# A change to a kernel

A Trainium2 kernel in Tile for eight cores. Each change is traced through the code before it is run; then its result is given, and at the end why.

## The inputs

From the reference program:

~~~python
D_MODEL = 1024
BATCH = 1
SEQ = 2048
DEPTH = 1
CHUNK = 64
Q_BLOCK = 128
A_HEADS = 4
A_DH = D_MODEL // 16
B_HEADS = 8
B_DH = D_MODEL // 16
IDX_HEADS = 16
IDX_DH = 64
TOPK_MAX = 256
D_FF = 4 * D_MODEL
EPS = 1e-6
D_MIX = A_HEADS * 2 * A_DH + B_HEADS * B_DH
IN_SIZES = (A_HEADS * 2 * A_DH, A_HEADS * 2 * A_DH, A_HEADS * 2 * A_DH,
            B_HEADS * B_DH, B_DH, B_DH,
            IDX_HEADS * IDX_DH, IDX_DH, IDX_HEADS)
N_IN = sum(IN_SIZES)
kernel_name = "hybrid_diffattn_dsa_adaln_block"
_drawn_inputs = setup_float32
def setup_float32(seed: int = 0) -> dict:
    key = jax.random.key(0)
    ks = jax.random.split(key, 16)
    nrm = jax.random.normal
    f32 = jnp.float32
    return {
        "x": nrm(ks[0], (BATCH, SEQ, D_MODEL), f32),
        "c": nrm(ks[1], (BATCH, D_MODEL), f32),
        "norm1_g": 1.0 + 0.02 * nrm(ks[2], (DEPTH, D_MODEL), f32),
        "norm2_g": 1.0 + 0.02 * nrm(ks[3], (DEPTH, D_MODEL), f32),
        "w_ada": nrm(ks[4], (DEPTH, D_MODEL, 6 * D_MODEL), f32) * D_MODEL ** -0.5,
        "b_ada": 0.02 * nrm(ks[5], (DEPTH, 6 * D_MODEL), f32),
        "w_in": nrm(ks[6], (DEPTH, D_MODEL, N_IN), f32) * D_MODEL ** -0.5,
        "lam_q1": 0.1 * nrm(ks[7], (DEPTH, A_DH), f32),
        "lam_k1": 0.1 * nrm(ks[8], (DEPTH, A_DH), f32),
        "lam_q2": 0.1 * nrm(ks[9], (DEPTH, A_DH), f32),
        "lam_k2": 0.1 * nrm(ks[10], (DEPTH, A_DH), f32),
        "subln_g": 1.0 + 0.02 * nrm(ks[11], (DEPTH, 2 * A_DH), f32),
        "w_out": nrm(ks[12], (DEPTH, D_MIX, D_MODEL), f32) * D_MIX ** -0.5,
        "w_ff1": nrm(ks[13], (DEPTH, D_MODEL, D_FF), f32) * D_MODEL ** -0.5,
        "w_ff2": nrm(ks[14], (DEPTH, D_FF, D_MODEL), f32) * D_FF ** -0.5,
        "final_g": 1.0 + 0.02 * nrm(ks[15], (D_MODEL,), f32),
    }
def setup_float32(seed=0):
    import zlib
    import numpy as np
    out = dict(_drawn_inputs(seed))
    spreads = {}
    factors = {'norm2_g': 10.555,
     'lam_q1': 37.576,
     'lam_k1': 59.432,
     'lam_q2': 33.307,
     'lam_k2': 53.107,
     'subln_g': 7.725,
     'final_g': 7.947}
    for name, (base, spread) in spreads.items():
        noise = np.random.default_rng([zlib.crc32(name.encode()), seed]).standard_normal(out[name].shape)
        drawn = base * np.exp(spread * noise) if base else spread * noise
        out[name] = __import__('jax').numpy.asarray(drawn.astype(out[name].dtype))
    for name, factor in factors.items():
        out[name] = (out[name] * factor).astype(out[name].dtype)
    return out
def setup_inputs():
    return {k: jnp.asarray(v).astype(jnp.bfloat16) for k, v in setup_float32(0).items()}
~~~

## The kernel

This version passes the check below. Parts that the changes do not touch are left out, as marked.

~~~python
import numpy as np
import ml_dtypes
from statistics import NormalDist
import concourse.bass as bass
from concourse import mybir
F32 = mybir.dt.float32
BF = mybir.dt.bfloat16
F16 = mybir.dt.float16
OP = mybir.AluOpType
AF = mybir.ActivationFunctionType
NEG = -1.0e17
BIGM = float(2 ** 40)
TOPK = 256
EPS = 1e-6
ROUNDS = 5
def input_shard_spec():
    ax = ("core_a", "core_b", "hbm")
    return {"w_ada": (None, None, ax), "b_ada": (None, ax)}
def _tables():
    nd = NormalDist()
    bf = ml_dtypes.bfloat16
    i64 = np.arange(64)
# ... lines 23 to 25 left out
    nm = np.zeros((8, 128, 2, 512), np.float32)
    pt = np.zeros((8, 128, 16), np.float32)
# ... lines 28 to 34 left out
        rel = k[None, :] - pid * 64 - i64[:, None]
# ... lines 36 to 64 left out
    cf = np.concatenate([eye, m8,
                         np.tile(np.arange(1, 17, dtype=np.float32), (128, 1))], 1).astype(np.float32)
    e16 = (np.arange(16)[:, None] == lane[None] % 16).astype(np.float16)
    return dict(qaug=qaug, cm=cm.astype(bf), nm=nm.astype(bf), pt=pt, kaug=kaug, cb=cb, cf=cf, e16=e16)
def kernel(tc, ins, outs):
    nc = tc.nc
    G8 = [list(range(8))]
    T = {k: nc.inline_tensor(v, name="ct_" + k) for k, v in _tables().items()}
    x, out = ins["x"], outs[0]
    w_in, w_out, w_ff1, w_ff2 = ins["w_in"], ins["w_out"], ins["w_ff1"], ins["w_ff2"]
    KB = 1024
    vg = nc.dram_tensor("vg", [8, 128, 2 * 581], BF)
    with tc.sbuf_pool(name="big", bufs=1) as big, tc.sbuf_pool(name="cst", bufs=1) as cst, \
            tc.sbuf_pool(name="rot", bufs=3) as rot, \
            tc.psum_pool(name="ps", bufs=1) as ps:
        R_A, R_B, R_C, R_D, R_E = 0, 64 * KB, 128 * KB, 144 * KB, 175 * KB
        def bt(shape, dt, off, name, bufs=1):
            return big.tile(shape, dt, name=name, tag=name, offset=off, bufs=bufs)
        def p3(shape, dt, name):
            return ps.tile(shape, dt, name=name, tag="s3", bufs=3, offset=0)
        def p2(shape, dt, name):
            return ps.tile(shape, dt, name=name, tag="s2", bufs=2, offset=0)
        def pmi(shape, dt, name):
            return ps.tile(shape, dt, name=name, tag="m", bufs=1, offset=14336)
        def pac(shape, dt, name):
            return ps.tile(shape, dt, name=name, tag="a", bufs=1, offset=12288)
        def pa3(name):
            return ps.tile([128, 3, 512], F32, name=name, tag="a3", bufs=1, offset=8192)
        def after(inst, dep):
            tc.add_manual_dep(inst.ins, dep.ins.name,
                              mybir.DependencyInfo(mybir.DependencyClass.Sync, mybir.DependencyReason.DATA), reason="order")
# ... lines 96 to 100 left out
        rows = cst.tile([31, 128], BF, name="rows")
# ... lines 102 to 110 left out
        cb = cst.tile([128, 1280], BF, name="cb")
        nc.scalar.dma_start(out=cb[:], in_=T["cb"][:])
        cf = cst.tile([128, 152], F32, name="cf")
# ... lines 114 to 117 left out
        idf, m8, i16 = cf[:, 0:128], cf[:, 128:136], cf[:, 136:152]
        pt = cst.tile([128, 16], F32, name="pt")
        e16 = cst.tile([16, 128], F16, name="e16")
        cm = cst.tile([128, 512], BF, name="cm")
        w = bt([128, 8, 3280], BF, R_A, "w")
        def wload(c0, c1):
            return nc.sync.dma_start(out=w[:, :, c0:c1], in_=w_in[0, :, c0:c1].rearrange("(a p) e -> p a e", p=128))
        AQ, AK, AV, BQ, BK, BV, IQ, IK, IW = 0, 512, 1024, 1536, 2048, 2112, 2176, 3200, 3264
# ... lines 126 to 129 left out
        nm = cst.tile([128, 2, 512], BF, name="nm")
        nc.sync.dma_start(out=nm[:], in_=T["nm"][bass.ds(pid, 1), :, :, :].rearrange("a p e k -> (a p) e k"))
        wload(IQ + 512, IQ + 1024)
        ss = cst.tile([128, 2], F32, name="ss")
# ... lines 134 to 136 left out
        mh = cst.tile([128, 8], F32, name="mh")
        nc.gpsimd.memset(mh[:], -0.5)
        rs = cst.tile([128, 2], F32, name="rs")
# ... lines 140 to 142 left out
        onesf = cst.tile([128, 128], F32, name="onesf")
# ... lines 144 to 148 left out
        rbc = cst.tile([128, 256], F32, name="rbc")
# ... lines 150 to 164 left out
        rT = cst.tile([128, 31], F32, name="rT")
        nc.vector.tensor_copy(out=rT[:], in_=pr[:, 0:31])
        ce = cst.tile([128, 8], F32, name="ce")
        nc.scalar.activation(out=ce[:], in_=rT[:, 0:8], func=AF.Exp, scale=-1.0)
        nc.vector.tensor_scalar(out=ce[:], in0=ce[:], scalar1=1.0, scalar2=None, op0=OP.add)
        nc.vector.reciprocal(out=ce[:], in_=ce[:])
        cond = cst.tile([128, 8], F16, name="cond")
# ... lines 172 to 177 left out
        mloc = cst.tile([128, 6], F32, name="mloc")
        nc.vector.tensor_tensor(out=mloc[:], in0=pmod[:, 0:6], in1=rT[:, 24:30], op=OP.add)
        mods = cst.tile([128, 8, 6], F32, name="mods")
        def gather(dst, src, pat=None):
            with tc.collective(replica_groups=G8, shared_outs=[dst], sems=1) as cc:
                pat = pat or ("R p f -> S R p f" if dst.space == bass.MemoryType.DRAM else "R p f -> S p R f")
                inc = cc.remote_dma_broadcast_einops(dst, src, remote_sem=cc.sems[0], repeat=pat)
                cc.wait_inc(cc.sems[0], inc, acquire=[dst])
        gather(mods[:], mloc[:])
        mod = mods[:].rearrange("p r c -> p (r c)")
        sh1, g1m, sh2, g2m = mod[:, 0:8], mod[:, 16:24], mod[:, 24:32], mod[:, 40:48]
        A1 = cst.tile([128, 8], F32, name="A1")
        A2 = cst.tile([128, 8], F32, name="A2")
        iA1 = nc.vector.scalar_tensor_tensor(out=A1[:], in0=mod[:, 8:16], scalar=1.0, in1=rT[:, 8:16], op0=OP.add, op1=OP.mult)
        nc.vector.scalar_tensor_tensor(out=A2[:], in0=mod[:, 32:40], scalar=1.0, in1=rT[:, 16:24], op0=OP.add, op1=OP.mult)
        lw = [wload(AK, AK + 512), wload(BK, BK + 128), wload(AV, AV + 512), wload(AQ, AQ + 512), wload(BQ, BQ + 512)]
        for i_ in lw:
# ... lines 195 to 200 left out
        lv = cst.tile([128, 2, 64], F32, name="lv")
        lvb = cst.tile([128, 4, 64], BF, name="lvb")
# ... lines 203 to 205 left out
        for dc in range(8):
            if dc % 3 == 2:
                nc.scalar.activation(out=hT[:, dc, :], in_=t1[:, dc, :], func=AF.Identity, scale=A1[:, dc:dc + 1], bias=sh1[:, dc:dc + 1])
            else:
                nc.vector.tensor_scalar(out=hT[:, dc, :], in0=t1[:, dc, :], scalar1=A1[:, dc:dc + 1], scalar2=sh1[:, dc:dc + 1],
                                        op0=OP.mult, op1=OP.add)
        def projT(dst, c0, m):
            for dc in range(8):
                nc.tensor.matmul(dst, lhsT=w[:, dc, c0:c0 + m], rhs=hT[:, dc, :], start=(dc == 0), stop=(dc == 7))
        pk = pmi([128, 512], F32, "pk")
        projT(pk[0:64, 0:256], IK, 64)
        ikl = cst.tile([128, 256], F16, name="ikl")
        nc.scalar.copy(out=ikl[0:64, :], in_=pk[0:64, 0:256])
        nc.vector.tensor_copy(out=ikl[64:128, :], in_=pk[0:64, 0:256])
        kgi = bt([128, 8, 256], F16, R_D + 8 * KB, "kgi")
        gather(kgi[:], ikl[:])
        iqx = bt([128, 4, 4, 8, 16], F16, R_D + 12 * KB, "iqx")
# ... lines 223 to 239 left out
        iwT = cst.tile([16, 256], F16, name="iwT")
        nc.vector.tensor_copy(out=iwT[:], in_=pw[0:16, 0:256])
        nc.tensor.matmul(pw[:, 256:512], lhsT=e16[:], rhs=iwT[:], start=True, stop=True)
        wblk = cst.tile([128, 8, 128], F16, name="wblk")
        nc.gpsimd.memset(wblk[:], 0.0)
        wv = wblk[:]
        for r in range(4):
            nc.vector.tensor_tensor(out=wblk[:, :, r * 40:r * 40 + 8],
                                    in0=pw[:, 256:512].rearrange("p (g r c) -> p g r c", g=8, r=4)[:, :, r, :],
                                    in1=m8.unsqueeze(1).to_broadcast([128, 8, 8]), op=OP.mult)
        O_16 = R_A + 52480
        sc = [bt([128, 1024], F32, R_C, "sc0"), bt([128, 2048], F32, R_C + 4096, "sc1")]
        s16 = [bt([128, 1024], F16, O_16, "s160"), bt([128, 2048], F16, O_16 + 2048, "s161")]
        cnt_e = [0]
        for t in range(2):
            gm = (2 * t + 1) * 512
            nc.gpsimd.memset(sc[t][0:64, gm:gm + 512], NEG)
            nc.gpsimd.memset(s16[t][0:64, gm:gm + 512], -60000.0)
            for g in range(2 * t + 2):
                acc = pac([128, 512], F32, "acc")
                jjs = [0, 1] if g <= 2 * t else [1]
                for u in range(4):
                    rels = []
                    for jj in jjs:
                        j = 2 * t + jj
                        S = p3([128, 2, 512], F32, "S")
                        for sf in range(2):
                            nc.tensor.matmul(S[:, sf, :], lhsT=iqx[sf * 64:sf * 64 + 64, j, u, :, :].rearrange("p q h -> p (q h)"),
                                             rhs=kgi[sf * 64:sf * 64 + 64, :, g * 64:g * 64 + 64], start=True, stop=True)
                        rel = bt([128, 2, 512], F16, R_E, "rel", 4)
                        if cnt_e[0] % 9 < 5:
                            nc.scalar.activation(out=rel[:], in_=S[:], func=AF.Relu)
                        else:
                            nc.vector.tensor_scalar(out=rel[:], in0=S[:], scalar1=0.0, scalar2=None, op0=OP.max)
                        cnt_e[0] += 1
                        rels.append((j, rel))
                    for j, rel in rels:
                        for sf in range(2):
                            ct = (j % 2) * 2 + sf
                            Gi = j * 8 + sf * 4 + u
                            lw = wblk[:, Gi // 4, (Gi % 4) * 32:(Gi % 4) * 32 + 32]
                            nc.tensor.matmul(acc[ct * 32:ct * 32 + 32, :], lhsT=lw, rhs=rel[:, sf, :],
                                             start=(u == 0), stop=(u == 3), tile_position=(0, ct * 32))
                dst = sc[t][:, g * 512:g * 512 + 512]
                if g < 2 * t:
                    nc.scalar.copy(out=dst, in_=acc[:])
                    nc.gpsimd.tensor_copy(out=s16[t][:, g * 512:g * 512 + 512], in_=dst)
                elif g == 2 * t:
                    nc.vector.tensor_tensor(out=dst, in0=acc[:], in1=nm[:, 0, :], op=OP.add)
                    nc.gpsimd.tensor_scalar(out=s16[t][:, g * 512:g * 512 + 512], in0=dst, scalar1=-60000.0, scalar2=None, op0=OP.max)
                else:
                    dst = dst[64:128, :]
                    nc.vector.tensor_tensor(out=dst, in0=acc[64:128, :], in1=nm[64:128, 1, :], op=OP.add)
                    nc.gpsimd.tensor_scalar(out=s16[t][64:128, g * 512:g * 512 + 512], in0=dst, scalar1=-60000.0, scalar2=None, op0=OP.max)
        kloc = bt([64, 9, 256], F16, R_D + 16 * KB, "kloc")
        for mq in range(2):
            pk2 = pmi([128, 512], F32, "pk2")
# ... lines 297 to 303 left out
        projT(pb[0:64, 0:256], BK, 64)
        nc.scalar.copy(out=kloc[:, 8, :], in_=pb[0:64, 0:256])
        for m0, m1 in ((0, 4), (4, 9)):
            gather(kg[0:64, m0:m1, :].rearrange("p m (j r i) -> p (m j) r i", j=4, r=8),
                   kloc[:, m0:m1, :].rearrange("p m (j i) -> p (m j) i", j=4), "R p a i -> S p a R i")
        vloc = bt([128, 2, 581], BF, R_D + 16 * KB + 4608, "vloc")
        nc.gpsimd.memset(vloc[:], 1.0)
        for t in range(2):
            pv = pmi([128, 512], F32, "pv")
            for dc in range(8):
                nc.tensor.matmul(pv[:], lhsT=hT[:, dc, t * 128:t * 128 + 128], rhs=w[:, dc, AV:AV + 512], start=(dc == 0), stop=(dc == 7))
            nc.scalar.copy(out=vloc[:, t, 0:516].rearrange("p (h v) -> p h v", h=4)[:, :, 0:128],
                           in_=pv[:].rearrange("p (h v) -> p h v", h=4))
            pv2 = pmi([128, 512], F32, "pv2")
# ... lines 318 to 327 left out
        for base, m0 in ((AQ, 0), (BQ, 8)):
            for mq in range(2):
# ... lines 330 to 332 left out
                v = pq2[:].rearrange("p (m q) -> p m q", m=2)
                dq_ = qa[0:64, m0 + 4 * mq:m0 + 4 * mq + 4, :].rearrange("p (m i) q -> p m i q", m=2)
                nc.scalar.mul(out=dq_[:, :, 0, :], in_=v[0:64], mul=0.125)
                nc.vector.tensor_scalar(out=dq_[:, :, 1, :], in0=v[64:128], scalar1=0.125, scalar2=None, op0=OP.mult)
        tc.no_sync_barrier()
        def st(name, n=2, dt=F32):
            return cst.tile([128, n], dt, name=name)
        mv = [st("mv0"), st("mv1")]
        bs0, bs1 = st("bs0", 6), st("bs1", 12)
        nc.vector.bn_stats(out=bs0[:], in_=sc[0][:, 0:256])
        nc.vector.bn_aggr(out=mv[0][:], in_=bs0[:])
        for g in range(2):
            nc.vector.bn_stats(out=bs1[:, g * 6:g * 6 + 6], in_=sc[1][:, g * 512:g * 512 + 512])
        nc.vector.bn_aggr(out=mv[1][:], in_=bs1[:])
        ph = st("ph")
        nc.gpsimd.memset(ph[:], 0.5)
        sig, glo, ghi, gg = st("sig"), st("glo"), st("ghi"), st("gg")
        tcur, cntp, d_, tmp, rc, nd_ = st("tcur"), [st("cnta"), st("cntb")], st("d_"), st("tmpk"), st("rc"), st("nd_")
        step = st("step")
        for t in range(2):
            nc.vector.tensor_scalar(out=sig[:, t:t + 1], in0=mv[t][:, 1:2], scalar1=1e-20, scalar2=None, op0=OP.add)
        nc.gpsimd.tensor_tensor(out=sig[:], in0=sig[:], in1=ph[:], op=OP.pow)
        nc.vector.tensor_tensor(out=gg[:], in0=sig[:], in1=pt[:, 4:6], op=OP.mult)
        nc.vector.tensor_scalar(out=glo[:], in0=gg[:], scalar1=0.25, scalar2=None, op0=OP.mult)
        nc.vector.tensor_scalar(out=ghi[:], in0=gg[:], scalar1=4.0, scalar2=None, op0=OP.mult)
        nc.vector.tensor_tensor(out=tcur[:], in0=sig[:], in1=pt[:, 2:4], op=OP.mult)
        for t in range(2):
            nc.vector.tensor_tensor(out=tcur[:, t:t + 1], in0=tcur[:, t:t + 1], in1=mv[t][:, 0:1], op=OP.add)
        junk = bt([128, 2048], F16, R_C + 12288, "junk")
        for rd in range(ROUNDS):
            c, cp = cntp[rd % 2], cntp[1 - rd % 2]
            for t in range(2):
                nc.vector.tensor_scalar(out=junk[:, 0:1024 * (t + 1)], in0=s16[t][:], scalar1=tcur[:, t:t + 1], scalar2=0.0,
                                        op0=OP.is_gt, op1=OP.add, accum_out=c[:, t:t + 1])
            nc.vector.tensor_scalar(out=d_[:], in0=c[:], scalar1=-247.5, scalar2=None, op0=OP.add)
            if rd > 0:
                nc.vector.scalar_tensor_tensor(out=tmp[:], in0=c[:], scalar=0.001, in1=cp[:], op0=OP.add, op1=OP.subtract)
                nc.vector.reciprocal(out=rc[:], in_=tmp[:])
                nc.vector.scalar_tensor_tensor(out=gg[:], in0=rc[:], scalar=-1.0, in1=step[:], op0=OP.mult, op1=OP.mult)
                nc.vector.tensor_tensor(out=gg[:], in0=gg[:], in1=glo[:], op=OP.max)
                nc.vector.tensor_tensor(out=gg[:], in0=gg[:], in1=ghi[:], op=OP.min)
            nc.vector.tensor_tensor(out=nd_[:], in0=d_[:], in1=d_[:], op=OP.mult)
            nc.vector.scalar_tensor_tensor(out=tmp[:], in0=nd_[:], scalar=30.0, in1=d_[:], op0=OP.is_gt, op1=OP.mult)
            nc.vector.tensor_tensor(out=step[:], in0=tmp[:], in1=gg[:], op=OP.mult)
            nc.vector.tensor_tensor(out=tcur[:], in0=tcur[:], in1=step[:], op=OP.add)
        rk, bb, vv, m16 = st("rk"), st("bb"), st("vv"), st("m16", 16)
        selT = bt([128, 16, 256], BF, R_D + 8 * KB, "selT")
        zt = bt([128, 2048], F32, R_A + 52480, "zt")
        oh = st("oh", 16)
        sel = [bt([128, 1024], BF, R_D + 16 * KB, "sel0"), bt([128, 2048], BF, R_D + 18 * KB, "sel1")]
        nc.vector.tensor_tensor(out=bb[:], in0=tcur[:], in1=sig[:], op=OP.subtract)
        for t in range(2):
            n = 1024 * (t + 1)
            nc.vector.tensor_scalar(out=junk[:, 0:n], in0=sc[t][:], scalar1=tcur[:, t:t + 1], scalar2=0.0,
                                    op0=OP.is_le, op1=OP.add, accum_out=rk[:, t:t + 1])
            nc.vector.tensor_scalar(out=rk[:, t:t + 1], in0=rk[:, t:t + 1], scalar1=float(TOPK - n), scalar2=None, op0=OP.add)
            nc.vector.scalar_tensor_tensor(out=zt[:, 0:n], in0=sc[t][:], scalar=bb[:, t:t + 1], in1=junk[:, 0:n],
                                           op0=OP.subtract, op1=OP.mult)
            nc.vector.max(out=m16[:, 0:8], in_=zt[:, 0:n])
            nc.vector.match_replace(out=zt[:, 0:n], in_to_replace=m16[:, 0:8], in_values=zt[:, 0:n], imm_value=0.0)
            nc.vector.max(out=m16[:, 8:16], in_=zt[:, 0:n])
            nc.vector.scalar_tensor_tensor(out=oh[:], in0=i16, scalar=rk[:, t:t + 1], in1=m16[:], op0=OP.is_equal, op1=OP.mult,
                                           accum_out=vv[:, t:t + 1])
            nc.vector.tensor_scalar(out=vv[:, t:t + 1], in0=vv[:, t:t + 1], scalar1=pt[:, 6 + t:7 + t], scalar2=pt[:, 8 + t:9 + t],
                                    op0=OP.mult, op1=OP.add)
            nc.vector.tensor_scalar(out=bb[:, t:t + 1], in0=bb[:, t:t + 1], scalar1=pt[:, 6 + t:7 + t], scalar2=None, op0=OP.mult)
            nc.vector.tensor_scalar(out=sel[t][:], in0=sc[t][:], scalar1=bb[:, t:t + 1], scalar2=vv[:, t:t + 1],
                                    op0=OP.subtract, op1=OP.is_ge)
        for n in range(2):
            nc.vector.tensor_tensor(out=lv[:, n, :], in0=lvb[:, 2 * n, :], in1=lvb[:, 2 * n + 1, :], op=OP.mult)
        lam = st("lam")
        nc.vector.reduce_sum(out=lam[:], in_=lv[:, 0:2, :], axis=mybir.AxisListType.X)
        nc.scalar.activation(out=lam[:], in_=lam[:], func=AF.Exp)
        nlam = st("nlam", 1)
        nc.vector.scalar_tensor_tensor(out=nlam[:], in0=lam[:, 0:1], scalar=-1.0, in1=lam[:, 1:2], op0=OP.mult, op1=OP.add)
        nc.vector.tensor_scalar(out=nlam[:], in0=nlam[:], scalar1=-0.2, scalar2=None, op0=OP.add)
        lsc, lis, le2 = st("lsc", 1), st("lis", 1), st("le2", 1)
        nc.vector.tensor_scalar(out=lsc[:], in0=nlam[:], scalar1=-1.0, scalar2=1.0, op0=OP.mult, op1=OP.max)
        nc.vector.tensor_tensor(out=lsc[:], in0=lsc[:], in1=nlam[:], op=OP.max)
        nc.vector.reciprocal(out=lis[:], in_=lsc[:])
        nc.vector.tensor_tensor(out=nlam[:], in0=nlam[:], in1=lis[:], op=OP.mult)
        nc.vector.tensor_scalar(out=le2[:], in0=lis[:], scalar1=lis[:], scalar2=EPS, op0=OP.mult, op1=OP.mult)
        nc.vector.tensor_scalar(out=le2[:], in0=le2[:], scalar1=1e-30, scalar2=None, op0=OP.max)
        def kap(b, m):
            return kg[:, m, b * 128:b * 128 + 128]
        def cmap(b):
            return cm[:, (b % 4) * 128:(b % 4) * 128 + 128]
        UNITS = [[0], [1], [2], [3], [4], [5], [6], [7], [8, 9], [10, 11], [12, 13, 14, 15]]
        oA = bt([128, 2, 4, 128], F32, R_D + 23 * KB, "oA")
        ssq = st("ssq", 8)
        sq2 = st("sq2", 128)
        for hp in range(2):
            a3 = pa3("accA")
            accs = [a3[:, k, :] for k in range(3)]
            def areg(n, lo=0):
                return accs[n // 3][lo:128, (n % 3) * 129:(n % 3) * 129 + 129]
            for un in UNITS:
                j0 = un[0] // 4
                nq = 256 - 64 * j0
                S = p2([128, 2, 512], F32, "S")
# ... lines 433 to 452 left out
                P = bt([128, 1024], BF, R_E + 8 * KB, "P", 4)
                nc.scalar.activation(out=P[:, 0:2 * per].rearrange("p (e q) -> p e q", e=2), in_=S[:, :, 0:per], func=AF.Exp)
                for bi, b in enumerate(un):
                    for hh in range(2):
                        h = 2 * hp + hh
                        for i in range(2):
                            f = (bi * 4 + hh * 2 + i) * nq - 64 * j0
                            for t in range(2):
                                q0, q1 = max(64 * j0, 128 * t), 128 * t + 128
                                if q1 <= q0:
                                    continue
                                n = (hh * 2 + i) * 2 + t
                                nc.tensor.matmul(areg(n, q0 - 128 * t), lhsT=P[:, f + q0:f + q1], rhs=vt[:, b, h * 129:h * 129 + 129],
                                                 start=(b == 0 and n % 3 == 0), stop=(b == 8 * t + 7), skip_group_check=True)
            rl = rot.tile([128, 8], F32, name="rl", tag="rl", bufs=2)
            for n in range(8):
                nc.vector.reciprocal(out=rl[:, n:n + 1], in_=areg(n)[:, 128:129])
            rlv = rl[:].rearrange("p (h i t) -> p h i t", h=2, i=2)
            nc.vector.tensor_scalar(out=rlv[:, :, 0, :], in0=rlv[:, :, 0, :], scalar1=lis[:], scalar2=None, op0=OP.mult)
            nc.vector.tensor_scalar(out=rlv[:, :, 1, :], in0=rlv[:, :, 1, :], scalar1=nlam[:], scalar2=None, op0=OP.mult)
            for hh in range(2):
                for t in range(2):
                    n1, n2 = hh * 4 + t, hh * 4 + 2 + t
                    tm = rot.tile([128, 128], F32, name="tm", tag="tm", bufs=2)
                    nc.vector.tensor_scalar(out=tm[:], in0=areg(n2)[:, 0:128], scalar1=rl[:, n2:n2 + 1], scalar2=None, op0=OP.mult)
                    od = oA[:, t, 2 * hp + hh, :]
                    nc.vector.scalar_tensor_tensor(out=od, in0=areg(n1)[:, 0:128], scalar=rl[:, n1:n1 + 1], in1=tm[:], op0=OP.mult, op1=OP.add)
                    nc.scalar.activation(out=sq2[:], in_=od, func=AF.Square, accum_out=ssq[:, t * 4 + 2 * hp + hh:t * 4 + 2 * hp + hh + 1])
        srt = st("srt", 8)
        ph8 = st("ph8", 8)
        nc.gpsimd.memset(ph8[:], 0.5)
        nc.gpsimd.tensor_tensor(out=srt[:], in0=ssq[:], in1=ph8[:], op=OP.pow)
        nc.vector.tensor_scalar(out=ssq[:], in0=ssq[:], scalar1=1.0 / 128, scalar2=le2[:], op0=OP.mult, op1=OP.add)
        nc.gpsimd.tensor_tensor(out=ssq[:], in0=ssq[:], in1=mh[:], op=OP.pow)
        nc.vector.tensor_scalar(out=srt[:], in0=srt[:], scalar1=lsc[:], scalar2=1.8446743e19, op0=OP.mult, op1=OP.is_le)
        nc.vector.tensor_tensor(out=ssq[:], in0=ssq[:], in1=srt[:], op=OP.mult)
        mixT = bt([128, 8, 256], BF, R_D + 4 * KB, "mixT")
        g8 = st("g8", 1)
        nc.vector.tensor_scalar(out=g8[:], in0=rT[:, 30:31], scalar1=0.8, scalar2=None, op0=OP.mult)
        onA = bt([128, 2, 4, 128], BF, R_D + 27 * KB, "onA")
        for t in range(2):
            for h in range(4):
                nc.vector.tensor_scalar(out=onA[:, t, h, :], in0=oA[:, t, h, :], scalar1=ssq[:, t * 4 + h:t * 4 + h + 1], scalar2=None, op0=OP.mult)
            pt4 = pmi([128, 4, 128], BF, "pt4")
            for h in range(4):
                nc.tensor.transpose(pt4[:, h, :], onA[:, t, h, :], idb)
            nc.vector.tensor_scalar(out=mixT[:, 0:4, t * 128:t * 128 + 128], in0=pt4[:], scalar1=g8[:], scalar2=None, op0=OP.mult)
        PB = []
        off = R_A
        for b in range(16):
            j0 = b // 4
# ... lines 504 to 511 left out
            for un in ([[b - 1, b]] if b >= 12 else [[b]]):
                nu = 1 if b >= 8 else 2
                hb = {0: 2, 1: 2, 2: 4, 3: 8}[j0]
                for u in range(nu):
                    S = p2([128, 2, 512], F32, "S")
# ... lines 517 to 527 left out
        w1 = {}
        def w1load(fq):
            w1[fq] = bt([128, 8, 1024], BF, R_A + fq * 16 * KB, "w1%d" % fq)
            nc.sync.dma_start(out=w1[fq][:], in_=w_ff1[0, :, fq * 1024:fq * 1024 + 1024].rearrange("(a p) e -> p a e", p=128))
        w1load(3)
        tc.no_sync_barrier()
        for t in range(2):
            for b4 in range(2 * t + 2):
                ps4 = pmi([128, 4, 128], BF, "ps4")
                for a in range(4):
                    b = b4 * 4 + a
                    nc.tensor.transpose(ps4[:, a, :], sel[t][:, b * 128:b * 128 + 128], idb)
                nc.scalar.copy(out=selT[:, b4 * 4:b4 * 4 + 4, t * 128:t * 128 + 128], in_=ps4[:])
        a3 = pa3("accB")
        accs = [a3[:, k, :] for k in range(3)]
        def breg(n, lo=0):
            return accs[n // 7][lo:128, (n % 7) * 65:(n % 7) * 65 + 65]
        for b in range(16):
# ... lines 546 to 594 left out
        nc.vector.reciprocal(out=rbc[:], in_=rbc[:])
# ... lines 596 to 620 left out
        for d4 in range(2):
            pg = pac([128, 4, 128], F32, "pg")
            for k in range(4):
                dgg = rot.tile([128, 128], F32, name="dgg", tag="dgg", bufs=2)
# ... lines 625 to 650 left out
~~~

## The check

Each version is built for the chip and then run in the instruction-level simulator with its race detector on. The run must end, and the outputs must be finite and agree with the reference within bounds. A version can fail by a data race, a semaphore race, a deadlock, NaN or inf, wrong values, a read of memory that it has not written, or a refusal by the build. The simulator fills memory that was never written with NaN and refuses most reads of bytes that still belong to an earlier tile. Tile gives a tile its slot at its first write; tiles of one tag take their slots in the order in which the code first writes them, while other ready work may be reordered; a deadlock over slots is found when the kernel is built. The race detector takes semaphore waits and drains, with what follows from them, as order. Queue order serves between TensorE's matmuls and transposes, except in the row-tile case below; on another engine it does not order a compute instruction's write after an earlier compute instruction's read, whatever the distance. It also counts as data races, when nothing orders them, two engines on one PSUM bank and 32-partition quadrant, reads included; two matmuls from different row tiles of one tiling mode into one bank and quadrant; and two Pool instructions in which different Q7 cores both read or both write the same 16 partitions, the cores being counted from each operand's start partition. A wait on an engine's compute instruction covers its earlier compute instructions. Most reads of SBUF or PSUM bytes last written under another tensor's name are refused, padding included.

## Change 1, to the kernel above

~~~diff
--- before.py
+++ after.py
@@ -247,50 +247,6 @@
             nc.vector.tensor_tensor(out=wblk[:, :, r * 40:r * 40 + 8],
                                     in0=pw[:, 256:512].rearrange("p (g r c) -> p g r c", g=8, r=4)[:, :, r, :],
                                     in1=m8.unsqueeze(1).to_broadcast([128, 8, 8]), op=OP.mult)
-        O_16 = R_A + 52480
-        sc = [bt([128, 1024], F32, R_C, "sc0"), bt([128, 2048], F32, R_C + 4096, "sc1")]
-        s16 = [bt([128, 1024], F16, O_16, "s160"), bt([128, 2048], F16, O_16 + 2048, "s161")]
-        cnt_e = [0]
-        for t in range(2):
-            gm = (2 * t + 1) * 512
-            nc.gpsimd.memset(sc[t][0:64, gm:gm + 512], NEG)
-            nc.gpsimd.memset(s16[t][0:64, gm:gm + 512], -60000.0)
-            for g in range(2 * t + 2):
-                acc = pac([128, 512], F32, "acc")
-                jjs = [0, 1] if g <= 2 * t else [1]
-                for u in range(4):
-                    rels = []
-                    for jj in jjs:
-                        j = 2 * t + jj
-                        S = p3([128, 2, 512], F32, "S")
-                        for sf in range(2):
-                            nc.tensor.matmul(S[:, sf, :], lhsT=iqx[sf * 64:sf * 64 + 64, j, u, :, :].rearrange("p q h -> p (q h)"),
-                                             rhs=kgi[sf * 64:sf * 64 + 64, :, g * 64:g * 64 + 64], start=True, stop=True)
-                        rel = bt([128, 2, 512], F16, R_E, "rel", 4)
-                        if cnt_e[0] % 9 < 5:
-                            nc.scalar.activation(out=rel[:], in_=S[:], func=AF.Relu)
-                        else:
-                            nc.vector.tensor_scalar(out=rel[:], in0=S[:], scalar1=0.0, scalar2=None, op0=OP.max)
-                        cnt_e[0] += 1
-                        rels.append((j, rel))
-                    for j, rel in rels:
-                        for sf in range(2):
-                            ct = (j % 2) * 2 + sf
-                            Gi = j * 8 + sf * 4 + u
-                            lw = wblk[:, Gi // 4, (Gi % 4) * 32:(Gi % 4) * 32 + 32]
-                            nc.tensor.matmul(acc[ct * 32:ct * 32 + 32, :], lhsT=lw, rhs=rel[:, sf, :],
-                                             start=(u == 0), stop=(u == 3), tile_position=(0, ct * 32))
-                dst = sc[t][:, g * 512:g * 512 + 512]
-                if g < 2 * t:
-                    nc.scalar.copy(out=dst, in_=acc[:])
-                    nc.gpsimd.tensor_copy(out=s16[t][:, g * 512:g * 512 + 512], in_=dst)
-                elif g == 2 * t:
-                    nc.vector.tensor_tensor(out=dst, in0=acc[:], in1=nm[:, 0, :], op=OP.add)
-                    nc.gpsimd.tensor_scalar(out=s16[t][:, g * 512:g * 512 + 512], in0=dst, scalar1=-60000.0, scalar2=None, op0=OP.max)
-                else:
-                    dst = dst[64:128, :]
-                    nc.vector.tensor_tensor(out=dst, in0=acc[64:128, :], in1=nm[64:128, 1, :], op=OP.add)
-                    nc.gpsimd.tensor_scalar(out=s16[t][64:128, g * 512:g * 512 + 512], in0=dst, scalar1=-60000.0, scalar2=None, op0=OP.max)
         kloc = bt([64, 9, 256], F16, R_D + 16 * KB, "kloc")
         for mq in range(2):
             pk2 = pmi([128, 512], F32, "pk2")
@@ -306,6 +262,55 @@
         for m0, m1 in ((0, 4), (4, 9)):
             gather(kg[0:64, m0:m1, :].rearrange("p m (j r i) -> p (m j) r i", j=4, r=8),
                    kloc[:, m0:m1, :].rearrange("p m (j i) -> p (m j) i", j=4), "R p a i -> S p a R i")
+        O_16 = R_A + 52480
+        sc = [bt([128, 1024], F32, R_C, "sc0"), bt([128, 2048], F32, R_C + 4096, "sc1")]
+        s16 = [bt([128, 1024], F16, O_16, "s160"), bt([128, 2048], F16, O_16 + 2048, "s161")]
+        cnt_e = [0]
+        def index(t):
+            gm = (2 * t + 1) * 512
+            nc.gpsimd.memset(sc[t][0:64, gm:gm + 512], NEG)
+            nc.gpsimd.memset(s16[t][0:64, gm:gm + 512], -60000.0)
+            for g in range(2 * t + 2):
+                acc = pac([128, 512], F32, "acc")
+                jjs = [0, 1] if g <= 2 * t else [1]
+                for u in range(4):
+                    rels, evs = [], []
+                    for jj in jjs:
+                        j = 2 * t + jj
+                        S = p3([128, 2, 512], F32, "S")
+                        for sf in range(2):
+                            nc.tensor.matmul(S[:, sf, :], lhsT=iqx[sf * 64:sf * 64 + 64, j, u, :, :].rearrange("p q h -> p (q h)"),
+                                             rhs=kgi[sf * 64:sf * 64 + 64, :, g * 64:g * 64 + 64], start=True, stop=True)
+                        rel = bt([128, 2, 512], F16, R_E, "rel", 4)
+                        if cnt_e[0] % 12 < (6 if t == 0 else 8):
+                            evs.append(nc.scalar.activation(out=rel[:], in_=S[:], func=AF.Relu))
+                        else:
+                            evs.append(nc.vector.tensor_scalar(out=rel[:], in0=S[:], scalar1=0.0, scalar2=None, op0=OP.max))
+                        cnt_e[0] += 1
+                        rels.append((j, rel))
+                    first = True
+                    for j, rel in rels:
+                        for sf in range(2):
+                            ct = (j % 2) * 2 + sf
+                            Gi = j * 8 + sf * 4 + u
+                            lw = wblk[:, Gi // 4, (Gi % 4) * 32:(Gi % 4) * 32 + 32]
+                            i_ = nc.tensor.matmul(acc[ct * 32:ct * 32 + 32, :], lhsT=lw, rhs=rel[:, sf, :],
+                                                  start=(u == 0), stop=(u == 3), tile_position=(0, ct * 32))
+                            if first:
+                                after(i_, evs[-1])
+                                first = False
+                dst = sc[t][:, g * 512:g * 512 + 512]
+                if g < 2 * t:
+                    nc.scalar.copy(out=dst, in_=acc[:])
+                    nc.vector.tensor_copy(out=s16[t][:, g * 512:g * 512 + 512], in_=dst)
+                elif g == 2 * t:
+                    nc.vector.tensor_tensor(out=dst, in0=acc[:], in1=nm[:, 0, :], op=OP.add)
+                    nc.vector.tensor_scalar(out=s16[t][:, g * 512:g * 512 + 512], in0=dst, scalar1=-60000.0, scalar2=None, op0=OP.max)
+                else:
+                    dst = dst[64:128, :]
+                    nc.vector.tensor_tensor(out=dst, in0=acc[64:128, :], in1=nm[64:128, 1, :], op=OP.add)
+                    nc.vector.tensor_scalar(out=s16[t][64:128, g * 512:g * 512 + 512], in0=dst, scalar1=-60000.0, scalar2=None, op0=OP.max)
+        index(0)
         vloc = bt([128, 2, 581], BF, R_D + 16 * KB + 4608, "vloc")
         nc.gpsimd.memset(vloc[:], 1.0)
         for t in range(2):
@@ -325,6 +330,66 @@
             for j in range(4):
                 nc.sync.dma_start(out=vt[s * 64:s * 64 + 64, 4 * j:4 * j + 4, :],
                                   in_=vgv[s, (j % 2) * 64:(j % 2) * 64 + 64, :, j // 2, :])
+        def st(name, n=2, dt=F32):
+            return cst.tile([128, n], dt, name=name)
+        ph = st("ph")
+        nc.gpsimd.memset(ph[:], 0.5)
+        junk = bt([128, 2048], F16, R_C + 12288, "junk")
+        sel, okk = [], []
+        def topk(t):
+            n = 1024 * (t + 1)
+            k1 = lambda nm_, c=1: st(nm_ + str(t), c)
+            mv, bs = k1("mv", 2), k1("bs", 12)
+            if t == 0:
+                nc.vector.bn_stats(out=bs[:, 0:6], in_=sc[0][:, 0:256])
+                nc.vector.bn_aggr(out=mv[:], in_=bs[:, 0:6])
+            else:
+                for g in range(2):
+                    nc.vector.bn_stats(out=bs[:, g * 6:g * 6 + 6], in_=sc[1][:, g * 512:g * 512 + 512])
+                nc.vector.bn_aggr(out=mv[:], in_=bs[:])
+            sig, glo, ghi, gg, tcur = k1("sig"), k1("glo"), k1("ghi"), k1("gg"), k1("tcur")
+            cnt, d_, tmp, step = [k1("cnta"), k1("cntb")], k1("d_"), k1("tmpk"), k1("step")
+            nc.vector.tensor_scalar(out=sig[:], in0=mv[:, 1:2], scalar1=1e-20, scalar2=None, op0=OP.add)
+            nc.gpsimd.tensor_tensor(out=sig[:], in0=sig[:], in1=ph[:, 0:1], op=OP.pow)
+            nc.vector.tensor_scalar(out=tcur[:], in0=sig[:], scalar1=pt[:, 2 + t:3 + t], scalar2=mv[:, 0:1], op0=OP.mult, op1=OP.add)
+            nc.vector.tensor_scalar(out=gg[:], in0=sig[:], scalar1=pt[:, 4 + t:5 + t], scalar2=None, op0=OP.mult)
+            nc.vector.tensor_scalar(out=glo[:], in0=gg[:], scalar1=0.25, scalar2=None, op0=OP.mult)
+            nc.vector.tensor_scalar(out=ghi[:], in0=gg[:], scalar1=4.0, scalar2=None, op0=OP.mult)
+            for rd in range(ROUNDS):
+                c, cp = cnt[rd % 2], cnt[1 - rd % 2]
+                nc.vector.tensor_scalar(out=junk[:, 0:n], in0=s16[t][:], scalar1=tcur[:], scalar2=0.0,
+                                        op0=OP.is_gt, op1=OP.add, accum_out=c[:])
+                nc.vector.tensor_scalar(out=d_[:], in0=c[:], scalar1=-247.5, scalar2=None, op0=OP.add)
+                if rd > 0:
+                    nc.vector.tensor_scalar(out=tmp[:], in0=c[:], scalar1=cp[:], scalar2=0.001, op0=OP.subtract, op1=OP.add)
+                    nc.vector.reciprocal(out=tmp[:], in_=tmp[:])
+                    nc.vector.scalar_tensor_tensor(out=gg[:], in0=tmp[:], scalar=-1.0, in1=step[:], op0=OP.mult, op1=OP.mult)
+                    nc.vector.tensor_scalar(out=gg[:], in0=gg[:], scalar1=glo[:], scalar2=ghi[:], op0=OP.max, op1=OP.min)
+                nc.vector.tensor_scalar(out=tmp[:], in0=d_[:], scalar1=d_[:], scalar2=30.0, op0=OP.mult, op1=OP.is_gt)
+                nc.vector.scalar_tensor_tensor(out=step[:], in0=d_[:], scalar=gg[:], in1=tmp[:], op0=OP.mult, op1=OP.mult)
+                nc.vector.tensor_tensor(out=tcur[:], in0=tcur[:], in1=step[:], op=OP.add)
+            rk, bb, vv, m16, oh = k1("rk"), k1("bb"), k1("vv"), k1("m16", 16), k1("oh", 16)
+            zt = bt([128, n], F32, R_A + 52480 + (6144 if t == 0 else 0), "zt%d" % t)
+            sl = bt([128, n], BF, R_D + (16 + 2 * t) * KB, "sel%d" % t)
+            sel.append(sl)
+            nc.vector.tensor_scalar(out=junk[:, 0:n], in0=sc[t][:], scalar1=tcur[:], scalar2=0.0,
+                                    op0=OP.is_le, op1=OP.add, accum_out=rk[:])
+            nc.vector.tensor_tensor(out=bb[:], in0=tcur[:], in1=sig[:], op=OP.subtract)
+            nc.vector.scalar_tensor_tensor(out=zt[:], in0=sc[t][:], scalar=bb[:], in1=junk[:, 0:n], op0=OP.subtract, op1=OP.mult)
+            nc.vector.tensor_scalar(out=rk[:], in0=rk[:], scalar1=float(TOPK - n), scalar2=None, op0=OP.add)
+            nc.vector.max(out=m16[:, 0:8], in_=zt[:])
+            nc.vector.match_replace(out=zt[:], in_to_replace=m16[:, 0:8], in_values=zt[:], imm_value=0.0)
+            nc.vector.max(out=m16[:, 8:16], in_=zt[:])
+            nc.vector.scalar_tensor_tensor(out=oh[:], in0=i16, scalar=rk[:], in1=m16[:], op0=OP.is_equal, op1=OP.mult, accum_out=vv[:])
+            okt = k1("okt")
+            nc.gpsimd.tensor_copy(out=okt[:], in_=vv[:])
+            okk.append(okt)
+            vv2, bb2 = k1("vv2"), k1("bb2")
+            nc.vector.tensor_scalar(out=bb2[:], in0=bb[:], scalar1=pt[:, 6 + t:7 + t], scalar2=None, op0=OP.mult)
+            nc.vector.tensor_scalar(out=vv2[:], in0=vv[:], scalar1=pt[:, 6 + t:7 + t], scalar2=pt[:, 8 + t:9 + t], op0=OP.mult, op1=OP.add)
+            nc.vector.tensor_scalar(out=sl[:], in0=sc[t][:], scalar1=bb2[:], scalar2=vv2[:], op0=OP.subtract, op1=OP.is_ge)
+        topk(0)
+        index(1)
         for base, m0 in ((AQ, 0), (BQ, 8)):
             for mq in range(2):
                 pq2 = pmi([128, 512], F32, "pq2")
@@ -333,71 +398,9 @@
                 v = pq2[:].rearrange("p (m q) -> p m q", m=2)
                 dq_ = qa[0:64, m0 + 4 * mq:m0 + 4 * mq + 4, :].rearrange("p (m i) q -> p m i q", m=2)
                 nc.scalar.mul(out=dq_[:, :, 0, :], in_=v[0:64], mul=0.125)
-                nc.vector.tensor_scalar(out=dq_[:, :, 1, :], in0=v[64:128], scalar1=0.125, scalar2=None, op0=OP.mult)
+                nc.scalar.mul(out=dq_[:, :, 1, :], in_=v[64:128], mul=0.125)
+        topk(1)
         tc.no_sync_barrier()
-        def st(name, n=2, dt=F32):
-            return cst.tile([128, n], dt, name=name)
-        mv = [st("mv0"), st("mv1")]
-        bs0, bs1 = st("bs0", 6), st("bs1", 12)
-        nc.vector.bn_stats(out=bs0[:], in_=sc[0][:, 0:256])
-        nc.vector.bn_aggr(out=mv[0][:], in_=bs0[:])
-        for g in range(2):
-            nc.vector.bn_stats(out=bs1[:, g * 6:g * 6 + 6], in_=sc[1][:, g * 512:g * 512 + 512])
-        nc.vector.bn_aggr(out=mv[1][:], in_=bs1[:])
-        ph = st("ph")
-        nc.gpsimd.memset(ph[:], 0.5)
-        sig, glo, ghi, gg = st("sig"), st("glo"), st("ghi"), st("gg")
-        tcur, cntp, d_, tmp, rc, nd_ = st("tcur"), [st("cnta"), st("cntb")], st("d_"), st("tmpk"), st("rc"), st("nd_")
-        step = st("step")
-        for t in range(2):
-            nc.vector.tensor_scalar(out=sig[:, t:t + 1], in0=mv[t][:, 1:2], scalar1=1e-20, scalar2=None, op0=OP.add)
-        nc.gpsimd.tensor_tensor(out=sig[:], in0=sig[:], in1=ph[:], op=OP.pow)
-        nc.vector.tensor_tensor(out=gg[:], in0=sig[:], in1=pt[:, 4:6], op=OP.mult)
-        nc.vector.tensor_scalar(out=glo[:], in0=gg[:], scalar1=0.25, scalar2=None, op0=OP.mult)
-        nc.vector.tensor_scalar(out=ghi[:], in0=gg[:], scalar1=4.0, scalar2=None, op0=OP.mult)
-        nc.vector.tensor_tensor(out=tcur[:], in0=sig[:], in1=pt[:, 2:4], op=OP.mult)
-        for t in range(2):
-            nc.vector.tensor_tensor(out=tcur[:, t:t + 1], in0=tcur[:, t:t + 1], in1=mv[t][:, 0:1], op=OP.add)
-        junk = bt([128, 2048], F16, R_C + 12288, "junk")
-        for rd in range(ROUNDS):
-            c, cp = cntp[rd % 2], cntp[1 - rd % 2]
-            for t in range(2):
-                nc.vector.tensor_scalar(out=junk[:, 0:1024 * (t + 1)], in0=s16[t][:], scalar1=tcur[:, t:t + 1], scalar2=0.0,
-                                        op0=OP.is_gt, op1=OP.add, accum_out=c[:, t:t + 1])
-            nc.vector.tensor_scalar(out=d_[:], in0=c[:], scalar1=-247.5, scalar2=None, op0=OP.add)
-            if rd > 0:
-                nc.vector.scalar_tensor_tensor(out=tmp[:], in0=c[:], scalar=0.001, in1=cp[:], op0=OP.add, op1=OP.subtract)
-                nc.vector.reciprocal(out=rc[:], in_=tmp[:])
-                nc.vector.scalar_tensor_tensor(out=gg[:], in0=rc[:], scalar=-1.0, in1=step[:], op0=OP.mult, op1=OP.mult)
-                nc.vector.tensor_tensor(out=gg[:], in0=gg[:], in1=glo[:], op=OP.max)
-                nc.vector.tensor_tensor(out=gg[:], in0=gg[:], in1=ghi[:], op=OP.min)
-            nc.vector.tensor_tensor(out=nd_[:], in0=d_[:], in1=d_[:], op=OP.mult)
-            nc.vector.scalar_tensor_tensor(out=tmp[:], in0=nd_[:], scalar=30.0, in1=d_[:], op0=OP.is_gt, op1=OP.mult)
-            nc.vector.tensor_tensor(out=step[:], in0=tmp[:], in1=gg[:], op=OP.mult)
-            nc.vector.tensor_tensor(out=tcur[:], in0=tcur[:], in1=step[:], op=OP.add)
-        rk, bb, vv, m16 = st("rk"), st("bb"), st("vv"), st("m16", 16)
-        selT = bt([128, 16, 256], BF, R_D + 8 * KB, "selT")
-        zt = bt([128, 2048], F32, R_A + 52480, "zt")
-        oh = st("oh", 16)
-        sel = [bt([128, 1024], BF, R_D + 16 * KB, "sel0"), bt([128, 2048], BF, R_D + 18 * KB, "sel1")]
-        nc.vector.tensor_tensor(out=bb[:], in0=tcur[:], in1=sig[:], op=OP.subtract)
-        for t in range(2):
-            n = 1024 * (t + 1)
-            nc.vector.tensor_scalar(out=junk[:, 0:n], in0=sc[t][:], scalar1=tcur[:, t:t + 1], scalar2=0.0,
-                                    op0=OP.is_le, op1=OP.add, accum_out=rk[:, t:t + 1])
-            nc.vector.tensor_scalar(out=rk[:, t:t + 1], in0=rk[:, t:t + 1], scalar1=float(TOPK - n), scalar2=None, op0=OP.add)
-            nc.vector.scalar_tensor_tensor(out=zt[:, 0:n], in0=sc[t][:], scalar=bb[:, t:t + 1], in1=junk[:, 0:n],
-                                           op0=OP.subtract, op1=OP.mult)
-            nc.vector.max(out=m16[:, 0:8], in_=zt[:, 0:n])
-            nc.vector.match_replace(out=zt[:, 0:n], in_to_replace=m16[:, 0:8], in_values=zt[:, 0:n], imm_value=0.0)
-            nc.vector.max(out=m16[:, 8:16], in_=zt[:, 0:n])
-            nc.vector.scalar_tensor_tensor(out=oh[:], in0=i16, scalar=rk[:, t:t + 1], in1=m16[:], op0=OP.is_equal, op1=OP.mult,
-                                           accum_out=vv[:, t:t + 1])
-            nc.vector.tensor_scalar(out=vv[:, t:t + 1], in0=vv[:, t:t + 1], scalar1=pt[:, 6 + t:7 + t], scalar2=pt[:, 8 + t:9 + t],
-                                    op0=OP.mult, op1=OP.add)
-            nc.vector.tensor_scalar(out=bb[:, t:t + 1], in0=bb[:, t:t + 1], scalar1=pt[:, 6 + t:7 + t], scalar2=None, op0=OP.mult)
-            nc.vector.tensor_scalar(out=sel[t][:], in0=sc[t][:], scalar1=bb[:, t:t + 1], scalar2=vv[:, t:t + 1],
-                                    op0=OP.subtract, op1=OP.is_ge)
         for n in range(2):
             nc.vector.tensor_tensor(out=lv[:, n, :], in0=lvb[:, 2 * n, :], in1=lvb[:, 2 * n + 1, :], op=OP.mult)
         lam = st("lam")
@@ -421,6 +424,8 @@
         oA = bt([128, 2, 4, 128], F32, R_D + 23 * KB, "oA")
         ssq = st("ssq", 8)
         sq2 = st("sq2", 128)
+        mone = st("mone", 8)
+        nc.gpsimd.memset(mone[:], -1.0)
         for hp in range(2):
             a3 = pa3("accA")
             accs = [a3[:, k, :] for k in range(3)]
@@ -464,39 +469,45 @@
                                 n = (hh * 2 + i) * 2 + t
                                 nc.tensor.matmul(areg(n, q0 - 128 * t), lhsT=P[:, f + q0:f + q1], rhs=vt[:, b, h * 129:h * 129 + 129],
                                                  start=(b == 0 and n % 3 == 0), stop=(b == 8 * t + 7), skip_group_check=True)
-            rl = rot.tile([128, 8], F32, name="rl", tag="rl", bufs=2)
-            for n in range(8):
-                nc.vector.reciprocal(out=rl[:, n:n + 1], in_=areg(n)[:, 128:129])
-            rlv = rl[:].rearrange("p (h i t) -> p h i t", h=2, i=2)
-            nc.vector.tensor_scalar(out=rlv[:, :, 0, :], in0=rlv[:, :, 0, :], scalar1=lis[:], scalar2=None, op0=OP.mult)
-            nc.vector.tensor_scalar(out=rlv[:, :, 1, :], in0=rlv[:, :, 1, :], scalar1=nlam[:], scalar2=None, op0=OP.mult)
+            acs = bt([128, 3, 387], F32, R_E, "acs")
+            nc.scalar.copy(out=acs[:, 0:2, :], in_=a3[:, 0:2, 0:387])
+            nc.scalar.copy(out=acs[:, 2, 0:258], in_=a3[:, 2, 0:258])
+            rl = rot.tile([128, 3, 3], F32, name="rl", tag="rl", bufs=2)
+            av = acs[:].rearrange("p e (k v) -> p e k v", v=129)
+            nc.gpsimd.tensor_tensor(out=rl[:, 0:2, :].unsqueeze(3), in0=av[:, 0:2, :, 128:129], in1=mone[:, 0:6].rearrange("p (e k o) -> p e k o", e=2, o=1), op=OP.pow)
+            nc.gpsimd.tensor_tensor(out=rl[:, 2, 0:2].unsqueeze(2), in0=av[:, 2, 0:2, 128:129], in1=mone[:, 0:2].unsqueeze(2), op=OP.pow)
             for hh in range(2):
                 for t in range(2):
-                    n1, n2 = hh * 4 + t, hh * 4 + 2 + t
-                    tm = rot.tile([128, 128], F32, name="tm", tag="tm", bufs=2)
-                    nc.vector.tensor_scalar(out=tm[:], in0=areg(n2)[:, 0:128], scalar1=rl[:, n2:n2 + 1], scalar2=None, op0=OP.mult)
+                    tms = []
+                    for i in range(2):
+                        n = hh * 4 + 2 * i + t
+                        tm = rot.tile([128, 128], F32, name="tm", tag="tm", bufs=2)
+                        c0 = (n % 3) * 129
+                        nc.gpsimd.tensor_scalar(out=tm[:], in0=acs[:, n // 3, c0:c0 + 128], scalar1=rl[:, n // 3, n % 3:n % 3 + 1],
+                                                scalar2=(nlam if i else lis)[:], op0=OP.mult, op1=OP.mult)
+                        tms.append(tm)
                     od = oA[:, t, 2 * hp + hh, :]
-                    nc.vector.scalar_tensor_tensor(out=od, in0=areg(n1)[:, 0:128], scalar=rl[:, n1:n1 + 1], in1=tm[:], op0=OP.mult, op1=OP.add)
+                    nc.gpsimd.tensor_tensor(out=od, in0=tms[0][:], in1=tms[1][:], op=OP.add)
                     nc.scalar.activation(out=sq2[:], in_=od, func=AF.Square, accum_out=ssq[:, t * 4 + 2 * hp + hh:t * 4 + 2 * hp + hh + 1])
         srt = st("srt", 8)
         ph8 = st("ph8", 8)
         nc.gpsimd.memset(ph8[:], 0.5)
         nc.gpsimd.tensor_tensor(out=srt[:], in0=ssq[:], in1=ph8[:], op=OP.pow)
-        nc.vector.tensor_scalar(out=ssq[:], in0=ssq[:], scalar1=1.0 / 128, scalar2=le2[:], op0=OP.mult, op1=OP.add)
+        nc.gpsimd.tensor_scalar(out=ssq[:], in0=ssq[:], scalar1=1.0 / 128, scalar2=le2[:], op0=OP.mult, op1=OP.add)
         nc.gpsimd.tensor_tensor(out=ssq[:], in0=ssq[:], in1=mh[:], op=OP.pow)
-        nc.vector.tensor_scalar(out=srt[:], in0=srt[:], scalar1=lsc[:], scalar2=1.8446743e19, op0=OP.mult, op1=OP.is_le)
-        nc.vector.tensor_tensor(out=ssq[:], in0=ssq[:], in1=srt[:], op=OP.mult)
+        nc.gpsimd.tensor_scalar(out=srt[:], in0=srt[:], scalar1=lsc[:], scalar2=1.8446743e19, op0=OP.mult, op1=OP.is_le)
+        nc.gpsimd.tensor_tensor(out=ssq[:], in0=ssq[:], in1=srt[:], op=OP.mult)
         mixT = bt([128, 8, 256], BF, R_D + 4 * KB, "mixT")
         g8 = st("g8", 1)
         nc.vector.tensor_scalar(out=g8[:], in0=rT[:, 30:31], scalar1=0.8, scalar2=None, op0=OP.mult)
         onA = bt([128, 2, 4, 128], BF, R_D + 27 * KB, "onA")
         for t in range(2):
             for h in range(4):
-                nc.vector.tensor_scalar(out=onA[:, t, h, :], in0=oA[:, t, h, :], scalar1=ssq[:, t * 4 + h:t * 4 + h + 1], scalar2=None, op0=OP.mult)
+                nc.gpsimd.tensor_scalar(out=onA[:, t, h, :], in0=oA[:, t, h, :], scalar1=ssq[:, t * 4 + h:t * 4 + h + 1], scalar2=None, op0=OP.mult)
             pt4 = pmi([128, 4, 128], BF, "pt4")
             for h in range(4):
                 nc.tensor.transpose(pt4[:, h, :], onA[:, t, h, :], idb)
-            nc.vector.tensor_scalar(out=mixT[:, 0:4, t * 128:t * 128 + 128], in0=pt4[:], scalar1=g8[:], scalar2=None, op0=OP.mult)
+            nc.scalar.activation(out=mixT[:, 0:4, t * 128:t * 128 + 128], in_=pt4[:], func=AF.Copy, scale=g8[:])
         PB = []
         off = R_A
         for b in range(16):
@@ -531,6 +542,7 @@
             nc.sync.dma_start(out=w1[fq][:], in_=w_ff1[0, :, fq * 1024:fq * 1024 + 1024].rearrange("(a p) e -> p a e", p=128))
         w1load(3)
         tc.no_sync_barrier()
+        selT = bt([128, 16, 256], BF, R_D + 8 * KB, "selT")
         for t in range(2):
             for b4 in range(2 * t + 2):
                 ps4 = pmi([128, 4, 128], BF, "ps4")
~~~

### Trace

1. The diff in order.
   - The index block moves below the kg gathers as `index(t)`. The eviction split changes, `after(i_, evs[-1])` is added, and the `s16` writes that read `dst` go from Pool to Vector.
   - `index(0)` runs before `vloc`.
   - `topk(t)` replaces the joint search, with `[128,1]` tiles named per t, `zt0` at R_A+58624, `zt1` at R_A+52480, and `sel0`/`sel1` at their old offsets.
   - The order becomes `topk(0)`, `index(1)`, q projections (second half on ScalarE), `topk(1)`.
   - `mone` is added. `acs` at R_E takes the three accA banks, and Pool does the normalisation.
   - The onA scaling moves to Pool and the mixT eviction to ScalarE. The `selT` declaration moves down.

2. Index loop.
   - t=0, g=0: `jjs=[0,1]`, and each u takes two S tiles of tag s3 (three slots of 4096 bytes, banks 0-5) and two `rel` slots of four.
   - t=0, g=1: `jjs=[1]`, so only ct 2 and 3 write, which is partitions 64-127. The eviction reads `acc[64:128, :]`.
   - t=1, g=3 is the same with gm=1536.
   - Rows 0-63 of those last columns come from the two memsets, in `s16` as well as `sc`. Every byte that `topk` reads is therefore written under its own name.

3. Can the added dependency close a cycle? `evs[-1]` needs its own two S matmuls and a `rel` slot. The next pair's `rel` tiles fit beside the present pair (2+2=4), and the pair after that needs only the acc matmuls of the earlier u. `after` makes the first acc matmul wait for an eviction that stands before it and whose result a later acc matmul already needs. No edge points backwards.

4. PE banks. S with sf=0 uses PE rows 0-63 and sf=1 rows 64-127. They write `S[:, 0, :]` and `S[:, 1, :]`, one bank each. Slots start at 0, 4096 and 8192, so sf=0 always meets an even bank and sf=1 an odd one. The acc column tiles share row position 0 in bank 6. The Trainium skill's PSUM page warns about different row tiles in one bank × quadrant; here they never share one.

5. Does the `s16` move break an operand rule? `dst[64:128]` and `s16[64:128]` both start at partition 64. The PSUM add has one PSUM input and one SBUF input. The fp32 maximum with -60000 comes before the F16 output, so NEG does not overflow. The former Pool write starting at partition 64 is gone, which leaves Pool's new operands starting at partition 0.

6. Lifetimes at R_A. `w` ends at 8·3280·2=52480. `s160` is 52480-54528 and `s161` 54528-58624. `zt0` is 58624-62720, below 65536, so it does not touch `s161`, which `index(1)` fills later. `zt1` covers 52480-60672. Its first write follows the last `s161` count in `topk(1)`, and its overlap with `zt0` follows `topk(0)`. The offset of `hT` is left out; `hT` must live until the q projections, so an overlap with `zt0` cannot be checked.

7. Lifetimes at R_D. `kloc` is 16384-20992, `vloc` 20992-23316, `sel0` 16384-18432 and `sel1` 18432-22528. Could `sel0` overwrite `kloc` before the gather has read it? Both gathers stand before `topk(0)`, and the first write of `sel0` must wait for kloc's release by all accessors. `sel1` comes after `vloc` is sent. `kgi` and `iqx` (8192-16384) are read by `index(1)`; `selT` on the same bytes is first written after the attention. These accesses are ordered.

8. Cross-core waits. The kg gather now precedes index work, but its source `kloc` depends only on `hT` and `w`, not on scores. `topk(0)` waits for its own sends; no gather that stands before `topk(0)` waits for `topk`. The collective order is alike on all cores, so no cycle shows.

9. `topk` by hand. Round 0: the count of s16 > tcur, d = c-247.5, mask = (d·d > 30), step = d·gg·mask. Round 1: tmp = c-cp+0.001, never zero for integer counts, then reciprocal and clamp by `glo`/`ghi`. Round 4 uses `cnt[0]` with previous `cnt[1]`. The columns `pt[:, 2+t]`, `4+t`, `6+t` and `8+t` match the old slices. `rk` = count of ≤ plus 256-n, as before. `vv2` and `bb2` replace in-place updates with the same formulae. `okt` is a Pool copy of `vv` into its own tile; nothing printed reads it. The results keep the old meaning.

10. Names. k1 tags end in 0 or 1 (`mv0`, `bs1`, `vv20`), and no two collide in print. `st` and `ph` are defined before `topk`. `lw` and `dst` are local to `index`. The printed later code uses `sel`, `lis`, `nlam`, `lsc` and `le2`, all still present.

11. `acs`: 3·387·4=4644 bytes at R_E, over dead `rel` slots and below P at R_E+8192. Two copies fill entries 0-1 fully and entry 2 up to column 258. Reads for n=0..7 reach entry 2 at k=0,1, so 258 columns suffice. `rl[:,2,2]` is neither written nor read. ScalarE reads banks 4-6 after the accA matmuls; the next hp reuses `a3` only after those copies release it. Pool reads only SBUF, as the skill demands.

12. `tm` with two slots: each (hh,t) writes both, the add reads both, and the next pair waits for that release. The slot order is consistent. `rl` by pow(-1) on positive sums is finite; (acc·rl)·lis or nlam equals the old product up to rounding. `mone` is memset before use, and its 2×3×1 view agrees in shape with the `av` slice.

13. ScalarE changes. `dq_[:, :, 1, :]` reads PSUM partitions 64-127 and writes 0-63, legal quadrant starts for 64 lanes. The Copy with `scale=g8[:]` uses a per-partition scale, which the Trainium skill lists as an ACTIVATE operand; bf16 is read from PSUM, which is allowed. The skill names no bar on Copy with a pointer scale.

14. Space. At 32-byte padding the search tiles go from about 800 to 1504 bytes; `mone` and `rl` add about 100. The growth is near 0.8 KiB. The total cannot be formed because cst and rot tiles are left out, so a small build risk remains.

15. Weighing. No certain fault was found. The riskiest new access is `sel0` over `kloc` while other traffic is live. It is closed by both gathers standing before `topk(0)` and by the release wait at `sl`'s first write. The remaining doubts are the hidden `hT` offset against `zt0` and the cst space. The forecast is that the version passes.

Verdict before the run: it passes the check (chance of passing: 77 in 100).

### Result

The version was refused by the build.

~~~text
ValueError: Not enough space for pool "rot" with 2.125 kb per partition, max_allocated=0 in MemoryType.SB. There was 1.6875 kb per partition left
Pool allocated at kernel.py:78
~~~

## Trying a fix

Step 14 names this risk. "rot" needs 2.125 kb (`rl` 128, `tm` 1024, `dgg` 1024 bytes); 1.6875 kb remain, 448 bytes too few. The per-t tiles of `k1` set it off. A repair must free 448; sharing their slots frees 736.

~~~diff
--- before.py
+++ after.py
@@ -339,5 +339,5 @@
         def topk(t):
             n = 1024 * (t + 1)
-            k1 = lambda nm_, c=1: st(nm_ + str(t), c)
+            k1 = lambda nm_, c=1: cst.tile([128, c], F32, name=nm_ + str(t), tag="tk_" + nm_)
             mv, bs = k1("mv", 2), k1("bs", 12)
             if t == 0:
~~~

One `topk` call's small tiles take 736 bytes at 32-byte padding, so one shared set leaves 288 bytes beyond the need of "rot". `topk(1)` first writes each slot after `topk(0)` has released it, and nothing in `topk(0)` depends on `index(1)`, so no slot cycle shows. Each tile is written before it is read. The main remaining risk is a fault hidden by the build error, such as the unprinted offset of `hT` against `zt0`. Chance of passing: 77 in 100.

The patched version passed the check.

The run confirms that sharing the `k1` slots frees enough space and that the build error hid no further fault that the check finds; the patched version was not run on a chip. The patch cures the fault. It gives up separate scratch for the two searches, so `topk(1)` waits for releases from `topk(0)`; `junk` was already shared. `okt`, which nothing printed reads, is another place to save, untested, but its two tiles take only 64 of the 448 bytes.

## Why change 1 failed

The rule, that a pool must fit what remains per partition, comes from the message; with tiles padded to 32 bytes the printed `rot` tags match its figure exactly. Before the change the two searches shared most of their small tiles, `mone` did not exist and `rl` took 32 bytes per slot. That left a slack of 352 bytes, which the growth of 800 exceeds.

On a chip. The build refuses this version, so no program exists and nothing reaches a chip.

The trace in hindsight. Step 14 went wrong only in its close. It found the growth correctly, "near 0.8 KiB", then ended on "The total cannot be formed because cst and rot tiles are left out". For `rot` the reason given is false: the three printed tags account for the whole pool, so no `rot` tag is hidden. For `cst` a lower bound can be formed.

`P` ends at R_E+16 KB, so `big` reaches at least 191 KB. Against about 208 KiB usable, as the Trainium skill's SBUF page gives it, 17408 bytes remain. The printed `cst` tiles after the change add up to 15360, with `cb` 2560, `nm` and `wblk` 2048 each and `cm` and `rbc` 1024 each the largest. That leaves 2048 for `rot`, 128 bytes short of its printed tags without any hidden tile; the true remainder is 320 lower still. In the patched version the same sum leaves 2784, which agrees with its pass.

Step 15 then ranked `sel0` over `kloc` as the riskiest access and did not list the growth as the first risk, although step 14 had it in hand.

To carry over. When a change adds tiles, or splits shared scratch tiles into per-iteration ones, form a lower bound against the usable SBUF even if some tiles are hidden: the printed, padded slots of each pool, and for a pool whose tiles are placed by offset the highest printed end, since such tiles may overlap. A bound that already exceeds the space decides the case.
